# A change to a kernel

A Trainium2 kernel in Tile. Each change is traced through the code before it is run; then its result is given, and at the end why.

## The inputs

From the reference program:

~~~python
D_MODEL = 1024
BATCH = 1
SEQ = 2048
DEPTH = 1
CHUNK = 64
N_MIXERS = 3
PLE_DIM = 256
D_FF = 4 * D_MODEL
NORM_EPS = 1e-6
SSM_GROUP = 16
SSM_GROUPS = D_MODEL // SSM_GROUP
SSM_STATE = 64
DT_MIN = 1e-3
DT_MAX = 1e-1
CONV_WIDTH = 3
FOX_HEAD_DIM = 64
FOX_HEADS = D_MODEL // FOX_HEAD_DIM
Q_BLOCK = 128
N_SSM_LAYERS = len(range(0, DEPTH, N_MIXERS))
N_CONV_LAYERS = len(range(1, DEPTH, N_MIXERS))
N_FOX_LAYERS = len(range(2, DEPTH, N_MIXERS))
kernel_name = "interleaved_s5_shortconv_fox_trunk"
_drawn_inputs = setup_inputs
def setup_inputs(seed: int = 0) -> dict:
    key = jax.random.key(seed)
    ks = jax.random.split(key, 26)
    f32 = jnp.float32
    nrm = lambda k, shape, s: jax.random.normal(k, shape, f32) * s
    gain = lambda k, shape: 1.0 + 0.05 * jax.random.normal(k, shape, f32)
    ns, nc, nf = N_SSM_LAYERS, N_CONV_LAYERS, N_FOX_LAYERS
    G, P, H = SSM_GROUPS, SSM_STATE, SSM_GROUP
    lam_im_init = jnp.broadcast_to(jnp.arange(P, dtype=f32) * math.pi, (ns, G, P))
    return {
        "x": nrm(ks[0], (BATCH, SEQ, D_MODEL), 1.0),
        "p": nrm(ks[1], (DEPTH, BATCH, SEQ, PLE_DIM), 1.0),
        "norm_mix": gain(ks[2], (DEPTH, D_MODEL)),
        "norm_ffn": gain(ks[3], (DEPTH, D_MODEL)),
        "norm_ple": gain(ks[4], (DEPTH, D_MODEL)),
        "norm_final": gain(ks[5], (D_MODEL,)),
        "ssm_lam_re": -0.5 + 0.01 * jax.random.normal(ks[6], (ns, G, P), f32),
        "ssm_lam_im": lam_im_init + 0.01 * jax.random.normal(ks[7], (ns, G, P), f32),
        "ssm_log_dt": jax.random.uniform(ks[8], (ns, G), f32, math.log(DT_MIN), math.log(DT_MAX)),
        "ssm_b_re": nrm(ks[9], (ns, G, P, H), (2 * H) ** -0.5),
        "ssm_b_im": nrm(ks[10], (ns, G, P, H), (2 * H) ** -0.5),
        "ssm_c_re": nrm(ks[11], (ns, G, H, P), (2 * P) ** -0.5),
        "ssm_c_im": nrm(ks[12], (ns, G, H, P), (2 * P) ** -0.5),
        "ssm_d": nrm(ks[13], (ns, D_MODEL), 1.0),
        "ssm_w_glu": nrm(ks[14], (ns, D_MODEL, 2 * D_MODEL), D_MODEL ** -0.5),
        "conv_w_in": nrm(ks[15], (nc, D_MODEL, 3 * D_MODEL), D_MODEL ** -0.5),
        "conv_w": nrm(ks[16], (nc, CONV_WIDTH, D_MODEL), CONV_WIDTH ** -0.5),
        "conv_w_out": nrm(ks[17], (nc, D_MODEL, D_MODEL), D_MODEL ** -0.5),
        "fox_w_in": nrm(ks[18], (nf, D_MODEL, 3 * D_MODEL + FOX_HEADS), D_MODEL ** -0.5),
        "fox_b_f": 3.0 + 0.5 * jax.random.normal(ks[19], (nf, FOX_HEADS), f32),
        "fox_w_out": nrm(ks[20], (nf, D_MODEL, D_MODEL), D_MODEL ** -0.5),
        "mlp_w1": nrm(ks[21], (DEPTH, D_MODEL, D_FF), D_MODEL ** -0.5),
        "mlp_w2": nrm(ks[22], (DEPTH, D_FF, D_MODEL), D_FF ** -0.5),
        "ple_w": nrm(ks[23], (DEPTH, PLE_DIM, D_MODEL), PLE_DIM ** -0.5),
        "ple_gate_w": nrm(ks[24], (DEPTH, D_MODEL, D_MODEL), D_MODEL ** -0.5),
    }
def setup_inputs(seed=0):
    import zlib
    import numpy as np
    out = dict(_drawn_inputs(seed))
    spreads = {}
    factors = {'norm_mix': 2.73,
     'norm_ple': 26.102,
     'ssm_lam_re': 64.0,
     'ssm_log_dt': 2.669,
     'ssm_b_re': 10.042,
     'ssm_b_im': 9.838,
     'ssm_c_re': 3.74,
     'ssm_c_im': 10.011}
    for name, (base, spread) in spreads.items():
        noise = np.random.default_rng([zlib.crc32(name.encode()), seed]).standard_normal(out[name].shape)
        drawn = base * np.exp(spread * noise) if base else spread * noise
        out[name] = __import__('jax').numpy.asarray(drawn.astype(out[name].dtype))
    for name, factor in factors.items():
        out[name] = (out[name] * factor).astype(out[name].dtype)
    return out
~~~

## The kernel

This version passes the check below. Parts that the changes do not touch are left out, as marked.

~~~python
import math
from contextlib import ExitStack
import concourse.bass as bass
import concourse.tile as tile
from concourse import mybir
from concourse.masks import make_identity
from concourse._compat import with_exitstack
F32 = mybir.dt.float32
F32R = mybir.dt.float32r
I32 = mybir.dt.int32
AF = mybir.ActivationFunctionType
ALU = mybir.AluOpType
PSUM = bass.MemoryType.PSUM
DRAM = bass.MemoryType.DRAM
P = 128
L = 2048
D = 1024
G = 64
H = 16
S = 64
T = 8
C = 128
HALF = T * C
KT = D // P
DFF = 4 * D
PLE = 256
EPS = 1e-6
NOCT = 8
MAGIC = 12582912.0
SHARED = ("xl", "xn", "ym")
MANUAL = {mybir.EngineType.PE, mybir.EngineType.DVE, mybir.EngineType.Pool, mybir.EngineType.Activation}
# ... lines 32 to 55 left out
):
# ... lines 57 to 61 left out
    def tt(o, a, b, op):
        return dve.tensor_tensor(out=o, in0=a, in1=b, op=op)
    def mul(o, a, b):
        return tt(o, a, b, ALU.mult)
    def add(o, a, b):
        return tt(o, a, b, ALU.add)
    def sub(o, a, b):
        return tt(o, a, b, ALU.subtract)
    def ts(o, a, s1, op0, s2=None, op1=None):
        if s2 is None:
            return dve.tensor_scalar(out=o, in0=a, scalar1=s1, scalar2=None, op0=op0)
        return dve.tensor_scalar(out=o, in0=a, scalar1=s1, scalar2=s2, op0=op0, op1=op1)
    def stt(o, a, s, b, op0, op1):
        return dve.scalar_tensor_tensor(out=o, in0=a, scalar=s, in1=b, op0=op0, op1=op1)
    def f32(ap):
        return ap.bitcast(F32)
    const = ctx.enter_context(tc.tile_pool(name="const", bufs=1))
    small = ctx.enter_context(tc.tile_pool(name="small", bufs=2))
    actp = ctx.enter_context(tc.tile_pool(name="actp", bufs=32))
    ps_tp = ctx.enter_context(tc.tile_pool(name="ps_tp", bufs=2, space=PSUM))
    ps_s5 = ctx.enter_context(tc.tile_pool(name="ps_s5", bufs=2, space=PSUM))
    sums0 = ExitStack()
    ps_x = sums0.enter_context(tc.tile_pool(name="ps_x", bufs=2, space=PSUM))
    ps_mm = None
    wp = ctx.enter_context(tc.tile_pool(name="wp", bufs=11, side="right"))
    dram = ctx.enter_context(tc.tile_pool(name="dram", bufs=1, space=DRAM))
    w_d = dram.tile([NOCT, P, 8 * P], F32, name="w_d")
    v_d = dram.tile([NOCT, P, 8 * P], F32, name="v_d")
    k_d = dram.tile([G, H, 15 * H], F32, name="k_d")
    y_d = dram.tile([KT, P, T, C], F32, name="y_d")
    pp_d = dram.tile([2, T, P, D], F32, name="pp_d")
    ident = const.tile([P, P], F32, name="ident")
    make_identity(nc, ident)
    al = const.tile([P, 8, NOCT, 2, 2, 4], F32, name="al")
    carry = const.tile([P, 2, 32], F32, name="carry")
    dve.memset(carry, 0.0)
    g_ffn = const.tile([P, KT], F32, name="g_ffn")
    g_ple = const.tile([P, KT], F32, name="g_ple")
    def rstd_steps(ss, n, name, res):
        v = small.tile([P, T], F32, tag="rs_v", name=f"v_{name}")[:, :n]
        ts(v, ss, 1.0 / D, ALU.mult, EPS, ALU.add)
        yield
        h = small.tile([P, T], I32, tag="rs_h", name=f"h_{name}")[:, :n]
        ts(h, v.bitcast(I32), 1, ALU.logical_shift_right)
        yield
        hf = small.tile([P, T], F32, tag="rs_f", name=f"hf_{name}")[:, :n]
        dve.tensor_copy(out=hf, in_=h)
        yield
        yi = small.tile([P, T], I32, tag="rs_i", name=f"yi_{name}")[:, :n]
# ... lines 111 to 113 left out
        for k in range(3):
            q = small.tile([P, T], F32, tag="rs_q", name=f"q{k}_{name}")[:, :n]
# ... lines 116 to 119 left out
            y2 = small.tile([P, T], F32, tag=f"rs_y{k}", name=f"y{k}_{name}", bufs=4 if k == 2 else 2)[:, :n]
# ... lines 121 to 125 left out
    def rstd_of(ss, n, name):
        res = []
        for _ in rstd_steps(ss, n, name, res):
            pass
        return res[0]
    def stat_loads(hb):
        tiles = []
        for t in range(T):
            for k in range(2):
                tl = actp.tile([P, 512], F32, tag="act", name=f"xld_{hb}_{t}_{k}")
                sp.dma_start(out=tl, in_=xv[hb, :, t, k * 512:(k + 1) * 512])
                tiles.append((t, k, tl))
        return tiles
    def stat_squares(hb, tiles, ss=None):
        if ss is None:
            ss = small.tile([P, 2, T], F32, tag="ss", name=f"ss_{hb}", bufs=1)
        for t, k, tl in tiles:
            act.activation(tl, tl, AF.Square, accum_out=ss[:, k, t:t + 1])
        return ss
    def stat_steps(hb, ss, res):
        s1 = small.tile([P, T], F32, tag="s1", name=f"s1_{hb}")
        add(s1, ss[:, 0], ss[:, 1])
        yield
        yield from rstd_steps(s1[:, :], T, f"x{hb}", res)
    s5 = ExitStack()
    par = s5.enter_context(tc.tile_pool(name="par", bufs=1, side="right"))
    tmp = ExitStack()
    pr0 = tmp.enter_context(tc.tile_pool(name="pr0", bufs=1, side="right"))
    ldt = pr0.tile([P, G], F32, name="ldt")
    sp.dma_start(out=ldt, in_=log_dt[0].partition_broadcast(P))
    lamn = pr0.tile([G, 2, 2, S], F32, name="lamn")
# ... lines 157 to 159 left out
    bn = [pr0.tile([G, S, H], F32, name=f"bn{i}") for i in range(2)]
    cn = [pr0.tile([G, H, S], F32, name=f"cn{i}") for i in range(2)]
    gmix = pr0.tile([G, H], F32, name="gmix")
# ... lines 163 to 168 left out
    dn = pr0.tile([H, 2, 4, 32], F32, name="dn")
# ... lines 170 to 172 left out
    gn = pr0.tile([KT, 2, P], F32, name="gn")
# ... lines 174 to 176 left out
    sgn = pr0.tile([P, 1], F32, name="sgn")
    pool.memset(sgn[0:S], 1.0)
    pool.memset(sgn[S:P], -1.0)
    zpad = pr0.tile([P, KT, 7 * H], F32, name="zpad")
# ... lines 181 to 183 left out
    def ptile(name, shape=(P, G), dt=F32):
        return pr0.tile(list(shape), dt, name=name)
    startup = ExitStack()
    startup.enter_context(tc.manual_schedule(engines={mybir.EngineType.Activation}))
    tpl = ps_tp.tile([P, 2, G], F32, tag="tp", name="tp_lam")
# ... lines 189 to 194 left out
    z1 = par.tile([P, G + 1, H], F32, name="z1")
    z2 = par.tile([P, G, H], F32, name="z2")
    y1 = par.tile([P, G, H], F32, name="y1")
    y2 = par.tile([P, G, H], F32, name="y2")
    def turned(above, below, hh, nm, pool_=None, tag="s5"):
        if pool_ is None:
            ps = ps_x.tile([P, 2, 8, G], F32, tag="x", name=f"bc_{nm}_{hh}")[:, 0]
        else:
            ps = pool_.tile([P, 8, G], F32, tag=tag, name=f"bc_{nm}_{hh}")
        for h in range(8):
            for half, src in enumerate((above, below)):
                if half:
                    pe.matmul(ps[S:P, h], src(hh * 8 + h), ident[0:G, 0:G], start=True, stop=True)
                else:
                    pe.transpose(out=ps[0:S, h], in_=src(hh * 8 + h), identity=ident[0:G, 0:G])
        return ps[:, :].rearrange("p h g -> p g h")
# ... lines 211 to 239 left out
    th = ptile("th")
# ... lines 241 to 286 left out
    pw_r = par.tile([P, 9, G], F32, name="pw_r")
    pw_i = par.tile([P, 9, G], F32, name="pw_i")
# ... lines 289 to 319 left out
    zt = pr0.tile([P, G, H], F32, name="zt")
# ... lines 321 to 328 left out
    tps = ps_tp.tile([P, 64], F32, tag="tp", name="tp_small")
# ... lines 330 to 343 left out
    dg = par.tile([P, H, H], F32, name="dg")
# ... lines 345 to 349 left out
    for lo, n in ((1, 1), (2, 2), (4, 4)):
        q1 = pr0.tile([P, 4, G], F32, tag="q1", name=f"q1_{lo}", bufs=2)[:, :n]
        q2 = pr0.tile([P, 4, G], F32, tag="q2", name=f"q2_{lo}", bufs=2)[:, :n]
        q3 = pr0.tile([P, 4, G], F32, tag="q3", name=f"q3_{lo}", bufs=2)[:, :n]
        q4 = pr0.tile([P, 4, G], F32, tag="q4", name=f"q4_{lo}", bufs=2)[:, :n]
# ... lines 355 to 363 left out
    sq = small.tile([P, 2, NOCT, 4], F32, name="sq", bufs=1)
# ... lines 365 to 389 left out
    beside = []
    def tick(n=None):
        for _ in range(n or TICK):
            if beside:
                g = beside.pop(0)
                if next(g, StopIteration) is not StopIteration:
                    beside.append(g)
    W_DVE, V_DVE = (0, 1), (0, 2, 4, 6)
    TICK = 4
    class Octet:
        def __init__(self, o, hb, sb, nb, rstd, sink):
            self.o, self.hb, self.sb, self.nb, self.rstd, self.sink = o, hb, sb, nb, rstd, sink
            self.g0, self.nm = 8 * o, f"{hb}_{o}"
        def tile(self, name, shape, tag=None):
            tag = tag or name
            if self.hb == 0 and tag in SHARED:
                return wp.tile(list(shape), F32, tag="w", name=f"{name}_{self.nm}")
            return self.sb.tile(list(shape), F32, tag=tag, name=f"{name}_{self.nm}", bufs=self.nb.get(tag, 1))
        def load(self):
            self.xl = self.tile("xl", (P, T, P))
            sp.dma_start(out=self.xl, in_=xv[self.hb, :, :, self.o * P:(self.o + 1) * P])
        def norm(self, by_dve=False):
            o, xl = self.o, self.xl
            self.xn = self.tile("xn", (P, 8, T, H))
            for t in range(T):
                o_, i_, r_ = self.xn[:, :, t], xl[:, t].rearrange("p (g h) -> p g h", h=H), self.rstd[0][:, t:t + 1]
                if by_dve:
                    ts(o_, i_, r_, ALU.mult)
                else:
                    act.activation(o_, i_, AF.Copy, scale=r_)
            if self.hb:
                self.wm = self.tile("wm", (P, 8, P))
                sp.dma_start(out=self.wm[:].rearrange("p g m -> p (g m)"), in_=w_d[o])
        def turn(self):
            self.u = self.tile("u", (P, 8, C))
            for k in range(2):
                ps = ps_tp.tile([P, 4, C], F32, tag="tp", name=f"tpu_{self.nm}_{k}")
                for j in range(4):
                    pe.transpose(out=ps[:, j], in_=self.xn[:, 4 * k + j].rearrange("p t h -> p (t h)"),
                                 identity=ident)
                act.copy(self.u[:, 4 * k:4 * k + 4], ps)
        def powers(self, pw, sl):
            return pw[:, sl, self.g0:self.g0 + 8].rearrange("p k g -> p g k").unsqueeze(3).broadcast_to([P, 8, 8, H])
        def spread(self, z):
            return z[:, self.g0:self.g0 + 8].unsqueeze(2).broadcast_to([P, 8, 8, H])
        def outer(self, name, sl, za, zb, on_pool):
            eng = pool if on_pool else dve
            a_ = self.tile(name, (P, 8, 8, H))
            n = 4 if on_pool else 8
            for j in range(0, 8, n):
                js = slice(j, j + n)
                b_ = self.tile(f"{name}b{j}", (P, n, 8, H), tag="pa" if on_pool else "tm")
                for t, w, z in ((a_[:, js], pw_r, za), (b_, pw_i, zb)):
                    eng.tensor_tensor(out=t, in0=self.powers(w, sl)[:, js], in1=self.spread(z)[:, js], op=ALU.mult)
                    if not on_pool:
                        tick()
                eng.tensor_tensor(out=a_[:, js], in0=a_[:, js], in1=b_, op=ALU.add)
                if not on_pool:
                    tick()
            return a_
        def make_w(self):
            self.gm = self.outer("gm", slice(7, None, -1), z1, z2, self.o not in W_DVE)
        def turn_w(self):
            self.wm = self.gm[:].rearrange("p g s h -> p g (s h)")
            for k in range(2):
                ps = ps_tp.tile([P, 4, P], F32, tag="tp", name=f"tpw_{self.nm}_{k}")
                for j in range(4):
                    pe.transpose(out=ps[:, j], in_=self.gm[:, 4 * k + j].rearrange("p s h -> p (s h)"), identity=ident)
                act.copy(self.wm[:, 4 * k:4 * k + 4], ps)
            sp.dma_start(out=w_d[self.o], in_=self.wm.rearrange("p g m -> p (g m)"))
        def make_v(self):
            o, g0 = self.o, self.g0
            if self.hb:
                self.vm = self.tile("vm", (P, 8, 8, H))
                sp.dma_start(out=self.vm[:].rearrange("p g k h -> p (g k h)"), in_=v_d[o])
            else:
                self.vm = self.outer("vm", slice(1, 9), y1, y2, o not in V_DVE)
                sp.dma_start(out=v_d[o], in_=self.vm[:].rearrange("p g k h -> p (g k h)"))
        def make_k(self):
            o, g0 = self.o, self.g0
            if self.hb == 0:
                vm = self.vm
                kp = ps_s5.tile([P, 2, P], F32, tag="s5", name=f"kp_{self.nm}")
                for j in range(2):
                    for q in range(4):
                        g = g0 + 4 * j + q
                        lhs = z1[:, g:g + 2].rearrange("p g h -> p (g h)")
                        qs = slice(32 * q, 32 * q + 32)
                        pe.matmul(out=kp[qs, j, 0:H], lhsT=lhs, rhs=y1[:, g], start=True, stop=True,
                                  tile_position=(0, 32 * q))
                        pe.matmul(out=kp[qs, j, H:P], lhsT=lhs,
                                  rhs=vm[:, 4 * j + q, 0:7].rearrange("p k h -> p (k h)"), start=True, stop=True,
                                  tile_position=(0, 32 * q))
                kt = self.tile("kt", (P, 2, P))
                act.copy(kt, kp)
                self.kt = kt
        def place_k(self):
            o, g0 = self.o, self.g0
            if self.hb == 0:
                kt = self.kt
                add(kt[:, :, 0:H], kt[:, :, 0:H], dg[:, 2 * o:2 * o + 2])
                for q in range(4):
                    sp.dma_start(
                        out=k_d[g0:g0 + 8].rearrange("(j q) h r -> q h j r", q=4)[q, :, :, 7 * H:],
                        in_=kt[32 * q:32 * q + H])
            self.mm = self.tile("mm", (P, 8, P))
            for s in range(T):
                sp.dma_start(
                    out=self.mm[s * H:(s + 1) * H],
                    in_=k_d[g0:g0 + 8].rearrange("g h r -> h g r")[:, :, (7 - s) * H:(7 - s) * H + P])
        def sums(self):
            if self.hb == 0:
                self.xs = ps_x.tile([P, 2, 4, C], F32, tag="x", name=f"xs_{self.nm}")
                for i in range(4):
                    for c in range(2):
                        for e in range(2):
                            pe.matmul(self.xs[e * S:(e + 1) * S, c, i], self.wm[:, 2 * i + e, c * S:(c + 1) * S],
                                      self.u[:, 2 * i + e], start=True, stop=True)
                return
            self.xs = self.tile("xs", (P, 2, 4, C))
            for e in range(2):
                ps = ps_s5.tile([P, 4, C], F32, tag="s5", name=f"s{e}_{self.nm}")
                for i in range(4):
                    pe.matmul(out=ps[:, i], lhsT=self.wm[:, 2 * i + e], rhs=self.u[:, 2 * i + e], start=True, stop=True)
                for c in range(2):
                    act.copy(self.xs[e * S:(e + 1) * S, c], ps[c * S:(c + 1) * S])
        def scan(self):
            xs, o, i0 = self.xs, self.o, 4 * self.o
            tm = self.tile("tm", (P, 16 * (C // 2)))
            def amul(k, src, n):
                t_ = tm[:, :16 * n].rearrange("p (a n) -> p a n", n=n)
                a_ = al[:, k, o].rearrange("p a r i -> p (a r i)").unsqueeze(2).broadcast_to([P, 16, n])
                s_ = src.rearrange("p r i c -> p (r i) c").unsqueeze(1).broadcast_to([P, 2, 8, n])
                mul(t_, a_, s_)
                t4 = tm[:, :16 * n].rearrange("p (a r i n) -> p a r i n", a=2, r=2, i=4)
                return t4[:, 0], t4[:, 1, ::-1]
            for k in range(6 if self.hb else 7):
                l = 1 << k
                t1, t2 = amul(k, xs[:, :, :, l - 1::2 * l], C // (2 * l))
                yield
                dst = xs[:, :, :, 2 * l - 1::2 * l]
                add(dst, dst, t1)
                yield
                add(dst, dst, t2)
                yield
            cr = carry[:, :, i0:i0 + 4].unsqueeze(3)
            if self.hb == 0:
                for k in range(5, -1, -1):
                    l = 1 << k
                    t1, t2 = amul(k, xs[:, :, :, 2 * l - 1:C - 1:2 * l], C // (2 * l) - 1)
                    yield
                    dst = xs[:, :, :, 3 * l - 1::2 * l]
                    add(dst, dst, t1)
                    yield
                    add(dst, dst, t2)
                    yield
                return
            self.es = es = self.tile("es", (P, 2, 4, C))
            e0 = es[:, :, :, 0:1]
            pool.tensor_copy(out=e0, in_=cr)
            for k in range(6, -1, -1):
                l = 1 << k
                t1, t2 = amul(k, es[:, :, :, 0::2 * l], C // (2 * l))
                yield
                dst = es[:, :, :, l::2 * l]
                add(dst, t1, xs[:, :, :, l - 1::2 * l])
                yield
                add(dst, dst, t2)
                yield
        def stack(self, by_dve=0):
            xs = self.xs
            if self.hb:
                dd = xs[:].rearrange("p r i c -> p (r i c)").rearrange("p (i e c) -> p i e c", i=4, e=2)
            else:
                dd = self.tile("dd", (P, 4, 2, C))
                dve.memset(dd[:, :, :, 0:1], 0.0)
            n = 0
            for e in range(2):
                for c in range(2):
                    if self.hb:
                        act.copy(dd[c * S:(c + 1) * S, :, e], self.es[e * S:(e + 1) * S, c])
                        continue
                    n += 1
                    o_, i_ = dd[c * S:(c + 1) * S, :, e, 1:], xs[e * S:(e + 1) * S, c, :, 0:C - 1]
                    if n > 4 - by_dve:
                        dve.tensor_copy(out=o_, in_=i_)
                    else:
                        act.copy(o_, i_)
            if self.hb == 0:
                act.copy(carry[:, :, 4 * self.o:4 * self.o + 4].unsqueeze(3), xs[:, :, :, C - 1:C])
            self.dd = dd[:, :, :, :].rearrange("p i e c -> p (i e) c")
        def outs(self):
            self.ym = self.tile("ym", (P, T, P), tag="xn" if self.hb else "ym")
            for k in range(2):
                ps = ps_s5.tile([P, 4, T, H], F32, tag="s5", name=f"y_{self.nm}_{k}")
                for j in range(4):
                    gl = 4 * k + j
                    o_ = ps[:, j].rearrange("p t h -> p (t h)")
                    pe.matmul(out=o_, lhsT=self.dd[:, gl], rhs=self.vm[:, gl].rearrange("p k h -> p (k h)"),
                              start=True, stop=False)
                    pe.matmul(out=o_, lhsT=self.u[:, gl], rhs=self.mm[:, gl], start=False, stop=True)
                act.activation(self.ym[:, :, 64 * k:64 * k + 64].rearrange("p t (g h) -> p g t h", h=H), ps,
                               AF.Gelu_apprx_tanh)
        def back(self):
            for k in range(2):
                ps = ps_tp.tile([P, 4, C], F32, tag="tp", name=f"tpy_{self.nm}_{k}")
                for j in range(4):
                    pe.transpose(out=ps[:, j], in_=self.ym[:, 4 * k + j], identity=ident)
                self.sink(self.o, k, ps[:].rearrange("p t c -> p (t c)"))
        def outs_turned(self):
            ym = self.tile("ym", (P, 8, C), tag="xn")
            for k in range(2):
                ps = ps_mm.tile([P, 4, C], F32, tag="mm", name=f"y_{self.nm}_{k}")
# ... lines 603 to 609 left out
            for t in range(T):
                pool.dma_start(out=yv[t], in_=ym[t * H:(t + 1) * H])
    def together(gens, *at):
        gens, n, at = list(gens), 0, list(at)
        while gens:
            gens = [g for g in gens if next(g, StopIteration) is not StopIteration]
            n += 1
            while at and at[0][0] <= n:
                at.pop(0)[1]()
    ah, al_ = {}, {}
    def new_act(kt, th, nm):
        ah[kt, th] = actp.tile([P, 512], F32R, tag="act", name=f"ah_{nm}_{kt}_{th}")
        al_[kt, th] = actp.tile([P, 512], F32R, tag="act", name=f"al_{nm}_{kt}_{th}")
        return ah[kt, th], al_[kt, th]
    def split(h_, l_, src):
        act.copy(h_, src)
        sub(l_, src, f32(h_))
    lows = []
    def sink0(kt, th, ps):
        h_, l_ = new_act(kt, th, "y0")
        act.copy(h_, ps)
        lows.append(lambda: sub(l_[:], ps, f32(h_[:])))
    def low(n):
        for _ in range(min(n, len(lows))):
            lows.pop(0)()
    class Ple:
        wh, wl, raw = {}, {}, {}
        def __init__(self, hb, th):
            self.hb, self.th, self.nm = hb, th, f"{hb}_{th}"
            self.last = (hb, th) == (1, 1)
        @classmethod
        def load_weights(cls):
            for k in range(2):
                for dh in range(2):
                    cls.raw[k, dh] = actp.tile([P, 512], F32, tag="act", name=f"plw_{k}_{dh}")
                    sp.dma_start(out=cls.raw[k, dh], in_=ple_w[0, k * P:(k + 1) * P, dh * 512:(dh + 1) * 512])
        @classmethod
        def weights(cls):
            for i, raw in cls.raw.items():
                cls.wh[i] = actp.tile([P, 512], F32R, tag="act", name="plwh_%d_%d" % i)
                cls.wl[i] = actp.tile([P, 512], F32R, tag="act", name="plwl_%d_%d" % i)
                act.copy(cls.wh[i], raw)
        @classmethod
        def weights_rest(cls):
            for i, raw in cls.raw.items():
                pool.tensor_tensor(out=cls.wl[i], in0=raw, in1=f32(cls.wh[i][:]), op=ALU.subtract)
        def tiles(self, name, dt=F32):
            if self.last:
                t = wp.tile([P, 2, 512], dt, tag="w", name=f"{name}_{self.nm}")
                return [t[:, k] for k in range(2)]
            return [actp.tile([P, 512], dt, tag="act", name=f"{name}_{self.nm}_{k}")[:] for k in range(2)]
        def load(self):
            self.pl = [t.rearrange("p (a b) -> p a b", a=2) for t in self.tiles("pl")]
            for j in range(2):
                sp.dma_start(out=self.pl[j], in_=pv[self.hb, :, 4 * self.th + 2 * j:4 * self.th + 2 * j + 2])
        def turn(self, early=False):
            self.h = self.tiles("ph", F32R)
            self.ps = []
            for k in range(2):
                ps = (ps_s5 if early else ps_tp).tile([P, 4, C], F32, tag="s5" if early else "tp", name=f"tpp_{self.nm}_{k}")
                for t in range(4):
                    pe.transpose(out=ps[:, t], in_=self.pl[t // 2][:, t % 2, k * P:(k + 1) * P], identity=ident)
                pf = ps[:].rearrange("p t c -> p (t c)")
                act.copy(self.h[k], pf)
                self.ps.append(pf)
        def rest(self):
            self.lo = self.tiles("plo", F32R)
            for k in range(2):
                sub(self.lo[k], self.ps[k], f32(self.h[k]))
        def product(self, ts_):
            wh, wl = self.wh, self.wl
            for t in ts_:
                cs_ = slice(t * C, t * C + C)
                o_ = wp.tile([P, 2, 512], F32, tag="w", name=f"po_{self.nm}_{t}")
                for dh in range(2):
                    ps = ps_s5.tile([P, 512], F32, tag="s5", name=f"pp_{self.nm}_{t}_{dh}")
                    for k in range(2):
                        pe.matmul(out=ps, lhsT=self.h[k][:, cs_], rhs=wh[k, dh], start=k == 0, stop=False)
                        pe.matmul(out=ps, lhsT=self.h[k][:, cs_], rhs=wl[k, dh], start=False, stop=False)
                        pe.matmul(out=ps, lhsT=self.lo[k][:, cs_], rhs=wh[k, dh], start=False, stop=k == 1)
                    act.copy(o_[:, dh], ps)
                act.dma_start(out=pp_d[self.hb, 4 * self.th + t], in_=o_[:].rearrange("p a b -> p (a b)"))
    wv = w_glu[0].rearrange("(k q) (s m) -> k q s m", q=P, s=2)
    EARLY = 5
    early = {}
    def early_load():
        for k in range(0, EARLY, 2):
            raw = wp.tile([P, 2, 512], F32, tag="w", name=f"raw_e{k}")
            for i in range(min(2, EARLY - k)):
                sp.dma_start(out=raw[:, i].rearrange("p (a b) -> p a b", a=2), in_=wv[k + i, :, :, 0:256])
                early["raw", k + i] = raw[:, i]
    def early_high():
        for k in range(EARLY):
            w_ = wp.tile([P, 2, 512], F32R, tag="w", name=f"w_glu_0_0_{k}")
            act.copy(w_[:, 0], early["raw", k])
            early["w", k] = w_[:, 0], w_[:, 1]
    def early_low():
        for k in range(EARLY):
            h_, l_ = early["w", k]
            sub(l_, early["raw", k], f32(h_))
            yield
    def early_product(t, which):
        if ("ps", t) not in early:
            early["ps", t] = ps_mm.tile([P, 2, 256], F32, tag="mm", name=f"glu_0_0_{t}")
        pf = early["ps", t][:].rearrange("p s m -> p (s m)")
        cs_ = slice(t * C, t * C + C)
        for k in range(EARLY):
            wh, wl = early["w", k]
            for i in which:
                lhs = al_[k, 0] if i == 2 else ah[k, 0]
                pe.matmul(out=pf, lhsT=lhs[:, cs_], rhs=wl if i == 1 else wh, start=k == 0 and i == 0, stop=False)
    sp0 = s5.enter_context(tc.tile_pool(name="s5p", bufs=1, side="right"))
    nb0 = dict(u=4, vm=4, mm=2, dd=2, gm=3, tm=2, kt=2)
    NP = NOCT // 2
    PLAN0 = [
        (1, [("make_k", 0), ("make_k", 1), ("norm", 2), ("turn_w", 2), ("some", 1), ("fill", 1), ("norm", 3), ("make_v", 3), ("make_w", 4)]),
        (7, [("rest", 1), ("place_k", 0), ("place_k", 1), ("turn_w", 3), ("some", 1),
              ("turn", 2), ("turn", 3), ("load", 4), ("load", 5), ("some", 1)]),
    ]
    PLAN1 = [
        (1, [("outs", -2), ("outs", -1), ("make_k", 0), ("make_k", 1), ("norm", 2), ("some", 1),
             ("back", -2), ("turn_w", 2), ("norm", 3), ("some", 1), ("make_v", 3), ("make_w", 4)]),
        (22, [("low", 1)]), (24, [("low", 1), ("back", -1), ("place_k", 0), ("place_k", 1), ("some", 1), ("turn_w", 3)]),
        (32, [("low", 1)]), (33, [("low", 1), ("turn", 2), ("some", 1), ("turn", 3), ("fill", None),
                                  ("load", 4), ("load", 5), ("some", 1)]),
        (38, [("rest", None)]),
    ]
    PLAN2 = [
        (1, [("outs", -2), ("outs", -1), ("make_k", 0), ("make_k", 1), ("some", 1), ("square", 2), ("back", -2), ("some", 1), ("square", 2)]),
        (22, [("low", 1)]), (24, [("low", 1), ("back", -1), ("place_k", 0), ("place_k", 1), ("some", 1), ("square", 2)]),
        (32, [("low", 1)]), (33, [("low", 1), ("some", 1), ("square", 2)]),
    ]
    PLE_TURN = {0: (0, 1), 1: (2,), 2: (3,)}
    ples = [Ple(j // 2, j % 2) for j in range(4)]
    with tc.manual_schedule(engines=MANUAL):
        rs0, rs1, s1 = [], [], []
        octs = [Octet(o, 0, sp0, nb0, rs0, sink0) for o in range(NOCT)]
        pairs = [octs[2 * k:2 * k + 2] for k in range(NP)]
        def each(k, *names):
            if 0 <= k < NP:
                for name in names:
                    for q in pairs[k]:
                        getattr(q, name)()
        todo = []
        def some(n):
            for _ in range(min(n, len(todo))):
                q, t = todo.pop(0)
                q.product((t,))
        def do(what, i=None):
            if what == "some":
                some(i)
            elif what == "square":
                square(i)
            elif what == "low":
                low(i)
            elif what == "call":
                i()
            elif what == "fill":
                if i not in PLE_TURN[0]:
                    ples[i].load()
                ples[i].turn()
            elif what == "rest":
                ples[i].rest()
                todo.extend((ples[i], t) for t in range(4))
            else:
                getattr(octs[i], what)()
# ... lines 776 to 805 left out
        def late_squares():
            s1.append(small.tile([P, T], F32, tag="s1", name="s1_1"))
            for t in range(T):
                tl = wp.tile([P, D], F32, tag="w", name=f"xld_1_{t}")
                pool.dma_start(out=tl, in_=xv[1, :, t])
                act.activation(tl, tl, AF.Square, accum_out=s1[0][:, t:t + 1])
                yield
        squares = late_squares()
        def square(n=1):
            for _ in range(n):
                next(squares, None)
        for k in range(NP):
# ... lines 818 to 820 left out
            elif k < NP - 1:
                plan0 = PLAN1
            else:
                plan0 = PLAN2
            at = [(n, lambda w=w, i=i: do(w, a + i if w not in ("some", "square", "low", "call", "fill", "rest") else
                                          k + 1 if w in ("fill", "rest") and i is None else i))
                  for n, acts in plan0 for w, i in acts
                  if not (w in ("load", "make_w", "make_v") and a + i >= NOCT)]
            if k == NP - 1:
                at += [(25, early_load), (36, early_high)]
            together((q.scan() for q in pairs[k]), *sorted(at, key=lambda t: t[0]))
            octs[a].stack(2)
            if k < NP - 1:
                octs[a + 2].sums()
            octs[b].stack(2)
            if k < NP - 1:
                octs[a + 2].make_v()
                octs[a + 3].sums()
                if a + 5 < NOCT:
# ... lines 840 to 842 left out
        ps_mm = ctx.enter_context(tc.tile_pool(name="ps_mm", bufs=4, space=PSUM))
# ... lines 844 to 857 left out
    xp = ctx.enter_context(tc.tile_pool(name="xp", bufs=8, reuse_waits="tile"))
    rawp = ctx.enter_context(tc.tile_pool(name="rawp", bufs=5, side="right", reuse_waits="tile"))
    xt = {}
    def load_x(hb):
        for t in range(T):
            xt[hb, t] = xp.tile([P, D], F32, tag="x", name=f"x{hb}_{t}")
            sp.dma_start(out=xt[hb, t], in_=xv[hb, :, t])
    tmps, aps = [], []
    def tmp_tile(nm, n=512):
        pool_, width = tmps[-1]
        return pool_.tile([P, width], F32, tag="t", name=nm, bufs=3)[:, :n]
    def weight(srcs, nm, parts=None):
        raw = rawp.tile([P, 512], F32, tag="raw", name=f"raw_{nm}")
        w = 512 // len(srcs)
        for i, src in enumerate(srcs):
            sp.dma_start(out=raw[:, i * w:(i + 1) * w] if len(src.shape) == 2
                         else raw[:].rearrange("p (a b) -> p a b", a=src.shape[1]), in_=src)
        if parts is None:
            w_ = wp.tile([P, 2, 512], F32R, tag="w", name=f"w_{nm}")
            parts = w_[:, 0], w_[:, 1]
        split(*parts, raw)
        return parts
    def mm3(ps, lh, ll, rh, rl, first, last):
        pe.matmul(out=ps, lhsT=lh, rhs=rh, start=first, stop=False)
        pe.matmul(out=ps, lhsT=lh, rhs=rl, start=False, stop=False)
        pe.matmul(out=ps, lhsT=ll, rhs=rh, start=False, stop=last)
    def half_rstd(hb, th, nm):
        ss = small.tile([P, 2, 4], F32, tag="ss2", name=f"ss_{nm}")
        for t in range(4):
            for k in range(2):
                junk = tmp_tile(f"jk_{nm}_{t}_{k}")
                act.activation(junk, xt[hb, 4 * th + t][:, k * 512:(k + 1) * 512], AF.Square,
                               accum_out=ss[:, k, t:t + 1])
        s1 = small.tile([P, 4], F32, tag="ss1", name=f"s1_{nm}")
        add(s1, ss[:, 0], ss[:, 1])
        return rstd_of(s1[:, :], 4, nm)
    def transposed(hb, th, gain, nm, ks=range(KT)):
        for k in ks:
            ps = ps_tp.tile([P, 4, C], F32, tag="tp", name=f"tpx_{nm}_{k}_{th}")
            for t in range(4):
                pe.transpose(out=ps[:, t], in_=xt[hb, 4 * th + t][:, k * P:(k + 1) * P], identity=ident)
            h_, l_ = new_act(k, th, nm)
            pf = ps[:].rearrange("p t c -> p (t c)")
            act.activation(h_, pf, AF.Copy, scale=gain[:, k:k + 1])
            stt(l_, pf, gain[:, k:k + 1], f32(h_[:]), ALU.mult, ALU.subtract)
    AHEAD = {4: (0, 1), 5: (2, 3), 6: (4, 5), 7: (6, 7)}
    FIRST = 1
    def glu(hb, between, mid=lambda: None):
        def piece(blk, k):
            parts = None
            if hb and blk == 0 and k >= 3:
                parts = [aps[0].tile([P, 512], F32R, tag="at", name=f"w{c}_glu_{k}")[:] for c in range(2)]
            return weight([wv[k, :, :, blk * 256:blk * 256 + 256]], f"glu_{hb}_{blk}_{k}", parts)
        def finish_step(blk, t, ps):
            sg_ = tmp_tile(f"sg_{hb}_{blk}_{t}", 256)
            act.activation(sg_, ps[:, 1], AF.Tanh, scale=0.5)
            m_ = tmp_tile(f"gm_{hb}_{blk}_{t}", 256)
            stt(m_, sg_, 1.0, ps[:, 0], ALU.add, ALU.mult)
            xd = xt[hb, t][:, blk * 256:blk * 256 + 256]
            stt(xd, m_, 0.5, xd, ALU.mult, ALU.add)
# ... lines 918 to 922 left out
        def products(blk, t, upto):
            ps, done = begun.pop((blk, t), (None, 0))
            if ps is None:
                ps = ps_mm.tile([P, 2, 256], F32, tag="mm", name=f"glu_{hb}_{blk}_{t}")
            pf = ps[:].rearrange("p s m -> p (s m)")
            cs_ = slice((t % 4) * C, (t % 4) * C + C)
            for k in range(done, upto):
                mm3(pf, ah[k, t // 4][:, cs_], al_[k, t // 4][:, cs_], wt[k][0], wt[k][1], k == 0, k == KT - 1)
            begun[blk, t] = ps, upto
            return ps
# ... lines 933 to 944 left out
                def one():
                    if ks:
                        nxt.append(piece(blk + 1, ks.pop(0)))
# ... lines 948 to 954 left out
    def mlp(hb, ap_):
        transposed(hb, 1, g_ffn, f"f{hb}")
        rs2 = []
        NG = DFF // 256
        def scales():
            for th in range(2):
                r = half_rstd(hb, th, f"f{hb}_{th}")
                r2 = small.tile([P, 4], F32, tag="r2", name=f"r2_{hb}_{th}", bufs=4)
                mul(r2, r, r)
                rs2.append(r2)
        def up(g):
# ... lines 966 to 968 left out
            for th in range(2):
                for f in range(2):
                    ps = ps_mm.tile([P, 512], F32, tag="mm", name=f"up_{hb}_{g}_{f}_{th}")
# ... lines 972 to 975 left out
                    r = ap_.tile([P, 512], F32, tag="ra", name=f"r_{hb}_{g}_{f}_{th}", bufs=4)
                    act.activation(r, ps, AF.Relu)
                    a_ = ap_.tile([P, 512], F32, tag="ra", name=f"a_{hb}_{g}_{f}_{th}", bufs=4)
                    stt(a_, ps, 0.0, r, ALU.max, ALU.mult)
                    h_ = ap_.tile([P, 512], F32R, tag="at", name=f"ath_{hb}_{g}_{f}_{th}")
                    l_ = ap_.tile([P, 512], F32R, tag="at", name=f"atl_{hb}_{g}_{f}_{th}")
# ... lines 982 to 984 left out
        def down(g, at):
            wt = {(f, dh): weight([w2[0, g * 256 + f * P:g * 256 + (f + 1) * P, dh * 512:(dh + 1) * 512]],
                                  f"w2_{hb}_{g}_{f}_{dh}") for dh in range(2) for f in range(2)}
            for t in range(T):
                cs_ = slice((t % 4) * C, (t % 4) * C + C)
                for dh in range(2):
                    ps = ps_mm.tile([P, 512], F32, tag="mm", name=f"dn_{hb}_{g}_{t}_{dh}")
# ... lines 992 to 1004 left out
    def gate(hb, ap_):
        rs3 = []
        for th in range(2):
# ... lines 1008 to 1010 left out
            r2 = small.tile([P, 4], F32, tag="r2", name=f"r3_{hb}_{th}", bufs=4)
            ts(r2, r, 0.5, ALU.mult)
            rs3.append(r2)
        ss = small.tile([P, 3, T], F32, tag="ss3", name=f"ss_o{hb}")
        for dh in range(2):
            wt = [weight([gate_w[0, k * P:(k + 1) * P, dh * 512:(dh + 1) * 512]], f"gw_{hb}_{dh}_{k}")
                  for k in range(KT)]
            for t in range(T):
                cs_ = slice((t % 4) * C, (t % 4) * C + C)
                pp = ap_.tile([P, 512], F32, tag="at", name=f"ppl_{hb}_{dh}_{t}")
                sp.dma_start(out=pp, in_=pp_d[hb, t, :, dh * 512:(dh + 1) * 512])
                n = 2 if dh == 1 and t == T - 1 else 1
                for i in range(n):
                    sl = slice(i * 512 // n, (i + 1) * 512 // n)
                    ps = ps_mm.tile([P, 512 // n], F32, tag="mm", name=f"gt_{hb}_{dh}_{t}_{i}")
# ... lines 1026 to 1039 left out
    LAST = {1: 0, 3: 2, 5: 4, 7: 6}
    def finish(hb, t0, t1, ss):
        n = t1 - t0
        s1 = small.tile([P, 4], F32, tag="s13", name=f"s1_o{hb}_{t0}")[:, :n]
# ... lines 1044 to 1057 left out
    sp1 = sb1.enter_context(tc.tile_pool(name="s5q", bufs=1, reuse_waits="tile"))
# ... lines 1059 to 1062 left out
    EVERY = 4
    def scan_part(o, n, one):
        if not hasattr(o1[o], "gen"):
            o1[o].gen = o1[o].scan()
        for i in range(n):
            if next(o1[o].gen, StopIteration) is StopIteration:
                break
            if i % EVERY == EVERY - 1:
                one()
    for o in range(NOCT):
        b_ = 3 + 10 * o // 3
        for at_, ph_, what in ((b_ - 2, 1, "load"), (b_ - 1, 1, "norm"), (b_, 0, "turn"), (b_ + 1, 0, "sums"), (b_ + 1, 1, "make_v"),
                               (b_ + 1, 1, "place_k"), (b_ + 1, 1, 13), (b_ + 2, 1, 13), (b_ + 3, 1, 99),
                               (b_ + 3, 1, "stack"), (b_ + 5, 0, "outs_turned")):
            plan.setdefault((at_, ph_), []).append((o, what))
    step = [0]
    def mixer1(ph_, one=lambda: None):
        for o, what in sorted(plan.get((step[0], ph_), []), key=lambda a: a[1] != "norm"):
            if isinstance(what, int):
                scan_part(o, what, one)
            else:
                getattr(o1[o], what)()
        step[0] += ph_
# ... lines 1086 to 1090 left out
    tmps[-1] = ctx.enter_context(tc.tile_pool(name="tp_", bufs=3, reuse_waits="tile")), 512
    ap_ = ctx.enter_context(tc.tile_pool(name="ap_", bufs=16, reuse_waits="tile"))
    aps.append(ap_)
    g_fin = ap_.tile([P, D], F32, name="g_fin", bufs=1)
# ... lines 1095 to 1097 left out
    def load_y(th):
        for k in range(KT):
            raw = rawp.tile([P, 512], F32, tag="raw", name=f"raw_y_{k}_{th}")
            sp.dma_start(out=raw[:].rearrange("p (t c) -> p t c", c=C), in_=y_d[k][:, 4 * th:4 * th + 4])
            h_, l_ = new_act(k, th, "y1")
            split(h_[:], l_[:], raw)
    load_y(0)
    def rest_of_half():
        load_y(1)
        load_x(1)
# ... lines 1108 to 1110 left out
_INS = ['x', 'p', 'norm_mix', 'norm_ffn', 'norm_ple', 'norm_final', 'ssm_lam_re', 'ssm_lam_im',
        'ssm_log_dt', 'ssm_b_re', 'ssm_b_im', 'ssm_c_re', 'ssm_c_im', 'ssm_d', 'ssm_w_glu',
        'mlp_w1', 'mlp_w2', 'ple_w', 'ple_gate_w']
_OUTS = [((1, 2048, 1024), 'float32')]
def kernel(**inputs):
# ... lines 1116 to 1122 left out
    for name in _INS:
        a = _np.ascontiguousarray(inputs[name])
        arrays[f"in_{name}_dram"] = a
        args.append(nc.dram_tensor(f"in_{name}_dram", a.shape, _mybir.dt.from_np(a.dtype), kind="ExternalInput").ap())
    for i, (shape, dtype) in enumerate(_OUTS):
        dt = _mybir.dt.from_np(_np.dtype(dtype))
        args.append(nc.dram_tensor(f"out_{i}_dram", shape, dt, kind="ExternalOutput").ap())
# ... lines 1130 to 1134 left out
~~~

## The check

Each version is built for the chip and then run in the instruction-level simulator with its race detector on. The run must end, and the outputs must be finite and agree with the reference within bounds. A version can fail by a data race, a semaphore race, a deadlock, NaN or inf, wrong values, a read of memory that it has not written, or a refusal by the build. The simulator fills memory that was never written with NaN and refuses most reads of bytes that still belong to an earlier tile. Tile gives a tile its slot at its first write; tiles of one tag take their slots in the order in which the code first writes them, while other ready work may be reordered; a deadlock over slots is found when the kernel is built.

## Change 1, to the kernel above

~~~diff
--- before.py
+++ after.py
@@ -466,37 +466,41 @@
                 self.vm = self.outer("vm", slice(1, 9), y1, y2, o not in V_DVE)
                 sp.dma_start(out=v_d[o], in_=self.vm[:].rearrange("p g k h -> p (g k h)"))
         def make_k(self):
-            o, g0 = self.o, self.g0
-            if self.hb == 0:
-                vm = self.vm
-                kp = ps_s5.tile([P, 2, P], F32, tag="s5", name=f"kp_{self.nm}")
-                for j in range(2):
-                    for q in range(4):
-                        g = g0 + 4 * j + q
-                        lhs = z1[:, g:g + 2].rearrange("p g h -> p (g h)")
-                        qs = slice(32 * q, 32 * q + 32)
-                        pe.matmul(out=kp[qs, j, 0:H], lhsT=lhs, rhs=y1[:, g], start=True, stop=True,
-                                  tile_position=(0, 32 * q))
-                        pe.matmul(out=kp[qs, j, H:P], lhsT=lhs,
-                                  rhs=vm[:, 4 * j + q, 0:7].rearrange("p k h -> p (k h)"), start=True, stop=True,
-                                  tile_position=(0, 32 * q))
-                kt = self.tile("kt", (P, 2, P))
-                act.copy(kt, kp)
-                self.kt = kt
+            kp = ps_s5.tile([P, 2, P], F32, tag="s5", name=f"kp_{self.nm}")
+            for j in range(2):
+                for q in range(4):
+                    g = self.g0 + 4 * j + q
+                    lhs = z1[:, g:g + 2].rearrange("p g h -> p (g h)")
+                    qs = slice(32 * q, 32 * q + 32)
+                    pe.matmul(out=kp[qs, j, 0:H], lhsT=lhs, rhs=y1[:, g], start=True, stop=True,
+                              tile_position=(0, 32 * q))
+                    pe.matmul(out=kp[qs, j, H:P], lhsT=lhs,
+                              rhs=self.vm[:, 4 * j + q, 0:7].rearrange("p k h -> p (k h)"), start=True, stop=True,
+                              tile_position=(0, 32 * q))
+            if self.o % 2 == 0:
+                self.kt = self.sb.tile([P, 4, P], F32, tag="kt", name=f"kt_{self.nm}", bufs=1)
+            else:
+                self.kt = octs[self.o - 1].kt
+            jo = 2 * (self.o % 2)
+            act.copy(self.kt[:, jo:jo + 2], kp)
         def place_k(self):
             o, g0 = self.o, self.g0
             if self.hb == 0:
-                kt = self.kt
-                add(kt[:, :, 0:H], kt[:, :, 0:H], dg[:, 2 * o:2 * o + 2])
+                a, kt, g0, n = octs[o - 1], self.kt, self.g0 - 8, 16
+                add(kt[:, :, 0:H], kt[:, :, 0:H], dg[:, 2 * o - 2:2 * o + 2])
                 for q in range(4):
                     sp.dma_start(
-                        out=k_d[g0:g0 + 8].rearrange("(j q) h r -> q h j r", q=4)[q, :, :, 7 * H:],
+                        out=k_d[g0:g0 + 16].rearrange("(j q) h r -> q h j r", q=4)[q, :, :, 7 * H:],
                         in_=kt[32 * q:32 * q + H])
-            self.mm = self.tile("mm", (P, 8, P))
+                mm = self.sb.tile([P, 16, P], F32, tag="mm", name=f"mm_{self.nm}", bufs=1)
+                a.mm, self.mm = mm[:, 0:8], mm[:, 8:16]
+            else:
+                n = 8
+                mm = self.mm = self.tile("mm", (P, 8, P))
             for s in range(T):
                 sp.dma_start(
-                    out=self.mm[s * H:(s + 1) * H],
-                    in_=k_d[g0:g0 + 8].rearrange("g h r -> h g r")[:, :, (7 - s) * H:(7 - s) * H + P])
+                    out=mm[s * H:(s + 1) * H],
+                    in_=k_d[g0:g0 + n].rearrange("g h r -> h g r")[:, :, (7 - s) * H:(7 - s) * H + P])
         def sums(self):
             if self.hb == 0:
                 self.xs = ps_x.tile([P, 2, 4, C], F32, tag="x", name=f"xs_{self.nm}")
@@ -556,25 +560,25 @@
                 yield
                 add(dst, dst, t2)
                 yield
-        def stack(self, by_dve=0):
+        def stack(self):
             xs = self.xs
             if self.hb:
                 dd = xs[:].rearrange("p r i c -> p (r i c)").rearrange("p (i e c) -> p i e c", i=4, e=2)
             else:
                 dd = self.tile("dd", (P, 4, 2, C))
-                dve.memset(dd[:, :, :, 0:1], 0.0)
-            n = 0
             for e in range(2):
                 for c in range(2):
+                    cs_, es_ = slice(c * S, c * S + S), slice(e * S, e * S + S)
                     if self.hb:
-                        act.copy(dd[c * S:(c + 1) * S, :, e], self.es[e * S:(e + 1) * S, c])
-                        continue
-                    n += 1
-                    o_, i_ = dd[c * S:(c + 1) * S, :, e, 1:], xs[e * S:(e + 1) * S, c, :, 0:C - 1]
-                    if n > 4 - by_dve:
-                        dve.tensor_copy(out=o_, in_=i_)
+                        act.copy(dd[cs_, :, e], self.es[es_, c])
+                    elif c:
+                        if e == 0:
+                            dve.memset(dd[cs_, :, :, 0:1], 0.0)
+                        dve.tensor_copy(out=dd[cs_, :, e, 1:], in_=xs[es_, c, :, 0:C - 1])
                     else:
-                        act.copy(o_, i_)
+                        if e == 0:
+                            pool.memset(dd[cs_, :, :, 0:1], 0.0)
+                        act.copy(dd[cs_, :, e, 1:], xs[es_, c, :, 0:C - 1])
             if self.hb == 0:
                 act.copy(carry[:, :, 4 * self.o:4 * self.o + 4].unsqueeze(3), xs[:, :, :, C - 1:C])
             self.dd = dd[:, :, :, :].rearrange("p i e c -> p (i e) c")
@@ -688,7 +692,7 @@
                         pe.matmul(out=ps, lhsT=self.h[k][:, cs_], rhs=wl[k, dh], start=False, stop=False)
                         pe.matmul(out=ps, lhsT=self.lo[k][:, cs_], rhs=wh[k, dh], start=False, stop=k == 1)
                     act.copy(o_[:, dh], ps)
-                act.dma_start(out=pp_d[self.hb, 4 * self.th + t], in_=o_[:].rearrange("p a b -> p (a b)"))
+                pool.dma_start(out=pp_d[self.hb, 4 * self.th + t], in_=o_[:].rearrange("p a b -> p (a b)"))
     wv = w_glu[0].rearrange("(k q) (s m) -> k q s m", q=P, s=2)
     EARLY = 5
     early = {}
@@ -719,25 +723,28 @@
                 lhs = al_[k, 0] if i == 2 else ah[k, 0]
                 pe.matmul(out=pf, lhsT=lhs[:, cs_], rhs=wl if i == 1 else wh, start=k == 0 and i == 0, stop=False)
     sp0 = s5.enter_context(tc.tile_pool(name="s5p", bufs=1, side="right"))
-    nb0 = dict(u=4, vm=4, mm=2, dd=2, gm=3, tm=2, kt=2)
+    nb0 = dict(u=4, vm=4, dd=2, gm=3, tm=2)
     NP = NOCT // 2
     PLAN0 = [
-        (1, [("make_k", 0), ("make_k", 1), ("norm", 2), ("turn_w", 2), ("some", 1), ("fill", 1), ("norm", 3), ("make_v", 3), ("make_w", 4)]),
-        (7, [("rest", 1), ("place_k", 0), ("place_k", 1), ("turn_w", 3), ("some", 1),
+        (1, [("make_k", 0), ("make_k", 1), ("norm", 2), ("turn_w", 2), ("some", 1), ("fill", 1), ("norm", 3),
+             ("make_v", 3), ("make_w", 4), ("lpl", 2)]),
+        (9, [("rest", 1), ("place_k", 1), ("turn_w", 3), ("some", 1),
               ("turn", 2), ("turn", 3), ("load", 4), ("load", 5), ("some", 1)]),
     ]
     PLAN1 = [
         (1, [("outs", -2), ("outs", -1), ("make_k", 0), ("make_k", 1), ("norm", 2), ("some", 1),
              ("back", -2), ("turn_w", 2), ("norm", 3), ("some", 1), ("make_v", 3), ("make_w", 4)]),
-        (22, [("low", 1)]), (24, [("low", 1), ("back", -1), ("place_k", 0), ("place_k", 1), ("some", 1), ("turn_w", 3)]),
-        (32, [("low", 1)]), (33, [("low", 1), ("turn", 2), ("some", 1), ("turn", 3), ("fill", None),
+        (27, [("place_k", 1)]),
+        (30, [("low", 1)]), (31, [("low", 1), ("back", -1), ("turn_w", 3), ("some", 1)]),
+        (37, [("low", 1)]), (38, [("low", 1), ("turn", 2), ("turn", 3), ("fill", None), ("lpl", 3),
                                   ("load", 4), ("load", 5), ("some", 1)]),
-        (38, [("rest", None)]),
+        (39, [("rest", None)]),
     ]
     PLAN2 = [
         (1, [("outs", -2), ("outs", -1), ("make_k", 0), ("make_k", 1), ("some", 1), ("square", 2), ("back", -2), ("some", 1), ("square", 2)]),
-        (22, [("low", 1)]), (24, [("low", 1), ("back", -1), ("place_k", 0), ("place_k", 1), ("some", 1), ("square", 2)]),
-        (32, [("low", 1)]), (33, [("low", 1), ("some", 1), ("square", 2)]),
+        (27, [("place_k", 1)]),
+        (30, [("low", 1)]), (31, [("low", 1), ("back", -1), ("some", 1), ("square", 2)]),
+        (37, [("low", 1)]), (38, [("low", 1), ("some", 4), ("square", 2)]),
     ]
     PLE_TURN = {0: (0, 1), 1: (2,), 2: (3,)}
     ples = [Ple(j // 2, j % 2) for j in range(4)]
@@ -762,11 +769,10 @@
                 square(i)
             elif what == "low":
                 low(i)
-            elif what == "call":
-                i()
+            elif what == "lpl":
+                if i < len(ples) and not hasattr(ples[i], "pl"):
+                    ples[i].load()
             elif what == "fill":
-                if i not in PLE_TURN[0]:
-                    ples[i].load()
                 ples[i].turn()
             elif what == "rest":
                 ples[i].rest()
@@ -822,17 +828,17 @@
                 plan0 = PLAN1
             else:
                 plan0 = PLAN2
-            at = [(n, lambda w=w, i=i: do(w, a + i if w not in ("some", "square", "low", "call", "fill", "rest") else
+            at = [(n, lambda w=w, i=i: do(w, a + i if w not in ("some", "square", "low", "lpl", "fill", "rest") else
                                           k + 1 if w in ("fill", "rest") and i is None else i))
                   for n, acts in plan0 for w, i in acts
                   if not (w in ("load", "make_w", "make_v") and a + i >= NOCT)]
             if k == NP - 1:
                 at += [(25, early_load), (36, early_high)]
             together((q.scan() for q in pairs[k]), *sorted(at, key=lambda t: t[0]))
-            octs[a].stack(2)
+            octs[a].stack()
             if k < NP - 1:
                 octs[a + 2].sums()
-            octs[b].stack(2)
+            octs[b].stack()
             if k < NP - 1:
                 octs[a + 2].make_v()
                 octs[a + 3].sums()
~~~

### Trace

1. Hunks in order.
 - `make_k`: the hb guard is gone. An even octet allocates `kt` [P,4,P] with bufs=1, and an odd octet takes `octs[self.o - 1].kt`.
 - `place_k`: for hb 0 it serves a pair, with one add on 4 `dg` columns, stores to 16 groups of `k_d`, and one `mm` [P,16,P] with bufs=1.
 - `stack`: no argument. The zero column is split between Pool (partitions 0–63) and DVE (64–127). ACT takes c=0, DVE takes c=1.
 - `product`: the store to `pp_d` moves from the ACT queue to the Pool queue.
 - `nb0` and the plans: `mm`, `kt` drop out of `nb0`; `place_k` runs only for index 1; `low`, `back`, `rest` and `some` move.
 - `do`: "call" is removed and "lpl" added; "fill" no longer loads.
 - Call sites: the exclusion tuple gets "lpl", and `stack()` takes no argument.

2. Names. `octs` is a local of the enclosing function, assigned before any method runs, so `octs[o - 1]` resolves by closure. The printed hb 1 plan lists "place_k" and "stack" but never "make_k", so the lost guard is not reached there. In hb 1 `place_k`, `o, g0` are set first and `n = 8`; `a` and `kt` are unused. `stack()` with no argument fits both halves. No printed plan entry uses "call".

3. Indices of `place_k`, pair 0: o=1, `self.g0 - 8` = 0. `make_k` copied octet 0 to `kt[:, 0:2]` and octet 1 to `kt[:, 2:4]`. Row block 32q, column j holds group 4j+q. The store views `k_d[0:16]` as (j=4, q=4); element q has shape [16, 4, 128], and `kt[32 * q:32 * q + H]` is [16, 4, 128]. `dg[:, 2 * o - 2:2 * o + 2]` is 0:4. For pair 3, o=7: g0=48, dg 12:16, groups 48–63. The load fills `mm[s*16:...]` as [16, 16, 128]; `a.mm` takes groups 0–7 and `self.mm` 8–15. `outs` indexes `self.mm[:, gl]`, which works on an AP. Values match.

4. Space. `mm` was 2 × 4 KiB and is 1 × 8 KiB; `kt` was 2 × 1 KiB and is 1 × 2 KiB. No growth.

5. Slots with bufs=1. Can `mm` of pair k wait on itself? Its earlier tile is read by `outs` of -2 and -1 at step 1 of pair k; the new tile is first written at step 27. `kt` of pair k is written at step 1, after the stores placed at step 27 (or 9) of pair k-1. Both octets' copies come before the one release. Previously both slots of a pair had to be free as well. Closed.

6. `stack`, PSUM. `xs` [P,2,4,C] puts c=0 in one 2 KiB bank and c=1 in the next (4·128·4 = 2048 bytes). ACT reads bank c=0 while DVE reads bank c=1. The Trainium skill says two engines collide on the same bank and quadrant only; different banks run clean. The `carry` copy reads both banks on ACT, and Tile orders same-bank pairs of engines. Each copy has one input, so the shift from partitions e·64 to c·64 has no second-input quadrant issue.

7. `stack`, SBUF. Column 0 of partitions 0–63 is written by `pool.memset(dd[cs_, :, :, 0:1], 0.0)` for both e, since the slice spans all of that dim; 64–127 by DVE likewise. Columns 1: are written for each (c, e): four cases, all covered. No unwritten byte, no overlap, and `dd` is in SBUF, so Pool may write it.

8. Product counts. `rest` of 0 is not printed; taking four products queued at the start (the old plan's totals agree), pair 0: 4→3, +4, two → 5. Pair 1: two, one, one → 1, +4 = 5. Pair 2: the same → 5. Pair 3: two, one → 2, then `("some", 4)` → 0. All 16 run. Step 39 is reached: `scan` for hb 0 yields 7·3 + 6·3 = 39 times, so "rest" at 39 fires.

9. `actp`, 32 slots. Weights hold 8. Pair 0 ends with ph0, plo0, ph1, plo1 (8) and pl2 (2): 18. Pair 1: product 0.3 frees 4 and eight y0 tiles arrive: 22; pl2 goes as ph2 comes, then plo2: 24. Pair 2: product 1.3 precedes `back` and frees 4; +8 = 28. Pair 3: product 2.3 frees 4; +8 = 32 at the low of step 38, with the weights still live. That fits exactly. The four products then free 8 for the last pair.

10. `wp`, 11 slots. Does pl3, loaded a pair earlier, or the later products overfill it? Pair 2 peaks near pl3, two xl/xn, two ym, one po: under 11. Pair 3 at step 38: ph3 and plo3 (one tile each), 3 raw, 5 weights = 10, so one slot is left when po 3.2, po 3.3 and the square loads begin. Each po is freed by its own store, which needs nothing later. Tight, but it moves.

11. PSUM tag "tp", 2 bufs. `back` leaves both tiles held until two `low`s, now at 30 and 31; `turn_w` 2, written at step 1, therefore stalls PE and ACT until then. DVE must reach step 31 without them. Its work up to there is scan steps, `place_k` at 27 and low 1. The add at 27 needs `kt`, whose copies sit in `make_k` ahead of `back` and `turn_w` on ACT. Closed. At 31, `back` -1 holds both tiles, then `turn_w` 3 stalls until 37 and 38; between them DVE runs only scan steps. `fill` at 38 holds both tiles; until `rest` at 39 only loads and a product on "s5" follow. In pair 0, `fill` 1 at step 1 is followed by norm, Pool outers and a load; `rest` 1 at 9 precedes `turn_w` 3.

12. Pool store. The second "some" of PLAN1 step 1 sits behind `turn_w` 2, so `pool.dma_start` holds Pool until step 31, and `make_v` 3 and `make_w` 4 wait behind it. Does DVE before 31 need those? The vm read by this pair's `make_k` was made in the previous pair, and the scan reads `xs`, `al`. No edge closes a cycle; the cost is time. Source and destination are both F32, so no cast. The readers in `gate` (partly left out) read `pp_d` through a Tile DRAM tile.

13. "lpl". `ples[2].load()` runs in pair 0, `ples[3].load()` in pair 1; "lpl" in pair 2 finds `pl` set and skips. `fill` uses 2 in pair 1 and 3 in pair 2, each already loaded. The lambda leaves i absolute, since "lpl" is in the tuple. Loads of 0 and 1 are in lines left out; the old "fill" skipped them too, so they were loaded there.

14. Weighing: no fault found on the printed lines. The riskiest access is the Pool store behind the stalled `turn_w` together with the delayed lows; it closes because `place_k` at 27 depends only on `act.copy(self.kt[:, jo:jo + 2], kp)`, issued ahead of the stall. The exact fit of 32 `actp` slots is second. If it failed, a deadlock would be the likeliest form. Forecast: it should pass.

Verdict before the run: it passes the check (chance of passing: 87 in 100).

### Result

The version passed the check.

## Why change 1 passed

A near version produced NaN or inf:

~~~text
NonfiniteError: pp_d_82 has 65536 nan elements, 100%
~~~

From that version to this one:

~~~diff
--- before.py
+++ after.py
@@ -745,5 +745,5 @@
         (27, [("place_k", 1)]),
         (30, [("low", 1)]), (31, [("low", 1), ("back", -1), ("some", 1), ("square", 2)]),
-        (37, [("low", 1)]), (38, [("low", 1), ("some", 1), ("square", 2)]),
+        (37, [("low", 1)]), (38, [("low", 1), ("some", 4), ("square", 2)]),
     ]
     PLE_TURN = {0: (0, 1), 1: (2,), 2: (3,)}
~~~

The weak point is the number of pops that the "some" calls ask for: each pop runs one queued `q.product((t,))`, and on the printed lines only `product` writes `pp_d`. Four `Ple` objects queue four products each, 16 in all. `rest` of the first object sits in lines left out, so its four being queued at the start is an assumption.

The change drops one `("some", 1)` from `PLAN1`, the one between `("turn", 2)` and `("turn", 3)`. `PLAN1` runs for two pairs. Before the change the calls were 3 + 5 + 5 + 4 = 17. With `("some", 1)` at step 38 of `PLAN2` they are 3 + 4 + 4 + 4 = 15, and one product stays in `todo`. With `("some", 4)` the budget is 18: two products are left at that point, both run, and `min(n, len(todo))` absorbs the surplus.

The near version differs in that one count. Its message, `pp_d_82 has 65536 nan elements, 100%`, fits one unwritten block: `gate` loads `pp` as [128, 512], which is 65536 elements. The last product in the queue is that of `ples[3]` with t = 3, so likely `pp_d[1, 7]`; the message does not name it. The rule, every queued product must be popped before `gate` reads, comes from the code and the message.

On a chip. No chip run of this version is shown, and a pass in the simulator leaves that open.

The trace in hindsight. Step 8 decided it: its queue counts, 5 left after each of the first three pairs and 2 before `("some", 4)`, recount correctly, and "All 16 run" holds.

Step 9 is false in "The four products then free 8": the call asks for four, but step 8 leaves two, so two run. Its 32-slot fit recounts.

Step 8 rests on the unprinted first `rest`; step 13 rests on unprinted loads of the first two objects. Step 10's "under 11" for pair 2 is an estimate. The pass settles the doubts over the exact `actp` fit, the `wp` rotation and the Pool store behind `turn_w`. Step 14 named that store as the riskiest access; the near version shows that the count in the last "some" call decided the outcome: at 1 the pops fall one short of the 16 products, at 4 they have two to spare.

To carry over. When a change moves or drops entries in a hand-written plan that drains a work queue, add up the pops over all trips of the loop and compare them with the items queued, since a leftover item here leaves a block of a DRAM buffer unwritten.
